# A change to a kernel

A Trainium2 kernel in Tile for eight cores. Each change is traced through the code before it is run; then its result is given, and at the end why.

## The inputs

From the reference program:

~~~python
D_MODEL = 2048
BATCH = 1
SEQ = 256
DEPTH = 2
HEAD_DIM = 128
A_HEADS = 6
A_HALF = HEAD_DIM // 2
A_WIDTH = A_HEADS * HEAD_DIM
B_HEADS = 6
B_WIDTH = B_HEADS * HEAD_DIM
B_Q_RANK = 512
B_KV_RANK = 256
IDX_HEADS = 16
IDX_DIM = 64
TOPK_MAX = 256
C_GROUPS = 4
C_GROUP_DIM = 128
C_WIDTH = C_GROUPS * C_GROUP_DIM
CHUNK = 128
MIX_WIDTH = A_WIDTH + B_WIDTH + C_WIDTH
IN_SIZES = (A_WIDTH, A_WIDTH, A_WIDTH, B_Q_RANK, B_KV_RANK, IDX_DIM, IDX_HEADS, C_WIDTH, C_WIDTH)
IN_COLS = sum(IN_SIZES)
MEM_LEN = 256
X_HEADS = 4
X_DIM = 128
FFN_HIDDEN = ((-(-8 * D_MODEL // 3) + 255) // 256) * 256
REL_BUCKETS = 32
REL_MAX_DIST = 128
REL_HEADS = A_HEADS + B_HEADS
Q_BLOCK = 128
EPS = 1e-6
kernel_name = "hybrid_diffattn_dsa_gmlp_block"
_drawn_inputs = setup_float32
def setup_float32(seed: int = 0) -> dict:
    key = jax.random.key(0)
    ks = iter(jax.random.split(key, 40))
    f32 = jnp.float32
    def nrm(shape, scale):
        return jax.random.normal(next(ks), shape, f32) * scale
    def gain(shape):
        return 1.0 + 0.05 * jax.random.normal(next(ks), shape, f32)
    L = DEPTH
    return {
        "x": nrm((BATCH, SEQ, D_MODEL), 1.0),
        "mem": nrm((BATCH, MEM_LEN, D_MODEL), 1.0),
        "rel_bias": nrm((REL_BUCKETS, REL_HEADS), 0.5),
        "mix_pre_g": gain((L, D_MODEL)),
        "mix_post_g": gain((L, D_MODEL)),
        "w_in": nrm((L, D_MODEL, IN_COLS), D_MODEL ** -0.5),
        "w_out": nrm((L, MIX_WIDTH, D_MODEL), MIX_WIDTH ** -0.5),
        "a_lambda": nrm((L, 4, A_HALF), 0.1),
        "a_sub_g": gain((L, HEAD_DIM)),
        "b_cq_g": gain((L, B_Q_RANK)),
        "b_ckv_g": gain((L, B_KV_RANK)),
        "b_w_uq": nrm((L, B_Q_RANK, B_HEADS, HEAD_DIM), B_Q_RANK ** -0.5),
        "b_w_qidx": nrm((L, B_Q_RANK, IDX_HEADS, IDX_DIM), B_Q_RANK ** -0.5),
        "b_w_uk": nrm((L, B_KV_RANK, B_HEADS, HEAD_DIM), B_KV_RANK ** -0.5),
        "b_w_uv": nrm((L, B_KV_RANK, B_HEADS, HEAD_DIM), B_KV_RANK ** -0.5),
        "c_ln_g": gain((L, C_WIDTH)),
        "c_ln_b": nrm((L, C_WIDTH), 0.02),
        "c_w_s": nrm((L, C_GROUPS, CHUNK, CHUNK), CHUNK ** -0.5),
        "c_b_s": 1.0 + nrm((L, C_GROUPS, CHUNK), 0.1),
        "x_pre_g": gain((L, D_MODEL)),
        "x_post_g": gain((L, D_MODEL)),
        "mem_g": gain((L, D_MODEL)),
        "x_wq": nrm((L, D_MODEL, X_HEADS, X_DIM), D_MODEL ** -0.5),
        "x_wkv": nrm((L, D_MODEL, 2, X_HEADS, X_DIM), D_MODEL ** -0.5),
        "x_wo": nrm((L, X_HEADS, X_DIM, D_MODEL), (X_HEADS * X_DIM) ** -0.5),
        "f_pre_g": gain((L, D_MODEL)),
        "f_post_g": gain((L, D_MODEL)),
        "f_w_gu": nrm((L, D_MODEL, 2, FFN_HIDDEN), D_MODEL ** -0.5),
        "f_w_down": nrm((L, FFN_HIDDEN, D_MODEL), FFN_HIDDEN ** -0.5),
    }
def setup_float32(seed=0):
    import zlib
    import numpy as np
    out = dict(_drawn_inputs(seed))
    spreads = {}
    factors = {'c_ln_g': 2.936, 'c_ln_b': 6.375, 'b_ckv_g': 3.322}
    for name, (base, spread) in spreads.items():
        noise = np.random.default_rng([zlib.crc32(name.encode()), seed]).standard_normal(out[name].shape)
        drawn = base * np.exp(spread * noise) if base else spread * noise
        out[name] = __import__('jax').numpy.asarray(drawn.astype(out[name].dtype))
    for name, factor in factors.items():
        out[name] = (out[name] * factor).astype(out[name].dtype)
    return out
def setup_inputs():
    return {k: jnp.asarray(v).astype(jnp.bfloat16) for k, v in setup_float32(0).items()}
~~~

## The kernel

This version passes the check below. Parts that the changes do not touch are left out, as marked.

~~~python
import math
import numpy as np
import concourse.bass as bass
from concourse import mybir
F32 = mybir.dt.float32
F16 = mybir.dt.float16
I32 = mybir.dt.int32
BF = mybir.dt.bfloat16
ALU = mybir.AluOpType
ACTF = mybir.ActivationFunctionType
AX = mybir.AxisListType
GROUPS = [list(range(8))]
NEG = -1.0e30
EPS = 1e-6
GC1 = 0.044715
GC0 = math.sqrt(2.0 / math.pi)
def input_shard_spec():
    ax = ("core_a", "core_b", "hbm")
    return {
        "x": (None, ax, None),
        "mem": (None, ax, None),
        "w_out": (None, None, ax),
        "f_w_gu": (None, None, None, ax),
        "f_w_down": (None, ax, None),
        "x_wkv": (None, None, "core_a", ("core_b", "hbm"), None),
    }
def _bucket_table():
    u = np.arange(512)
    dist = 255 - u
    n = np.maximum(dist, 0)
    nf = np.maximum(n, 1).astype(np.float32)
    large = 16 + (np.log(nf / np.float32(16)) / np.float32(math.log(8.0)) * np.float32(16)).astype(np.int32)
    b = np.where(n < 16, n, np.minimum(large, 31))
    oh = np.zeros((32, 512), np.float32)
    oh[b, u] = 1.0
    neg = np.zeros((12, 512), np.float32)
    neg[:, dist < 0] = NEG
    return oh, neg
def kernel(tc, ins, outs):
# ... lines 40 to 42 left out
    V, A, GP = nc.vector, nc.scalar, nc.gpsimd
# ... lines 44 to 67 left out
    LB = 32 * 513 + 512
    LA = 128 * 513 + 512
    tabB = nc.dram_tensor("tabB", [6, LB], BF)
    tabA = nc.dram_tensor("tabA", [1, LA], BF)
    import contextlib
    with contextlib.ExitStack() as es:
# ... lines 74 to 78 left out
        s1 = es.enter_context(tc.sbuf_pool(name="s1", bufs=1))
        pp = es.enter_context(tc.psum_pool(name="pp", bufs=8))
        def ps(dt=F32):
            return pp.tile([128, 512 if dt == F32 else 1024], dt, tag="ps", name="ps", bufs=7)
        def pl_():
            return pp.tile([128, 512], F32, tag="pl", name="pl", bufs=1)
        def mm(o, l, r, start, stop):
            nc.tensor.matmul(o, l, r, start=start, stop=stop)
        def chain(o, terms):
            n = len(terms)
            for i, (l, r) in enumerate(terms):
                mm(o, l, r, i == 0, i == n - 1)
        def PR(P2):
            return ((0, 0), (0, 1), (1, 0)) if P2 == 2 else ((0, 0),)
        xown = s1.tile([32, 2048], BF, tag="nrec", name="xown")
        sync.dma_start(out=xown[:], in_=ins["x"][0])
        identf = cst.tile([128, 128], F32, name="identf")
        sync.dma_start(out=identf[:], in_=d_id[:, :])
        g0 = s1.tile([32, 128], BF, tag="g0", name="g0")
        sync.dma_start(out=g0[:], in_=ins["mix_pre_g"][:, :].rearrange("l (r p) -> (l r) p", p=128))
        identb = cst.tile([128, 128], BF, name="identb")
        V.tensor_copy(identb[:], identf[:])
        identh = cst.tile([128, 128], F16, name="identh")
        GP.tensor_copy(identh[:], identf[:])
        def ones_tile(val, name, dt=F32):
            t = cst.tile([128, 128], dt, name=name)
            GP.memset(t[:], val)
            return t
# ... lines 107 to 109 left out
        onesr = cst.tile([1, 128], F32, name="onesr")
        GP.memset(onesr[:], 1.0)
        epsr = cst.tile([1, 32], F32, name="epsr")
        GP.memset(epsr[:], EPS)
        junk = cst.tile([1, 32], F32, name="junk")
        A.square(junk[:], epsr[:])
        def warm(rhs, n):
            p = ps()
            for _ in range(n):
                mm(p[:, 0:256], identb[:], rhs, True, True)
        G = cst.tile([128, 256], F32, name="G")
        GO = dict(mix_pre=(0, 16), mix_post=(32, 16), x_pre=(64, 16), x_post=(96, 16), cq=(128, 4), ckv=(136, 2), lng=(140, 4), lnb=(148, 4), sub=(156, 1),
                  f_pre=(160, 16), f_post=(192, 16), mem=(224, 16))
        def gcol(l, name):
            o, K = GO[name]
            return G[:, o + l * K:o + (l + 1) * K]
        def bg(l, name):
            return gcol(l, name).unsqueeze(2).broadcast_to([128, GO[name][1], 32])
        def load_win(l):
            w = w2.tile([128, 16, 618], BF, name=f"win{l}", offset=0)
# ... lines 130 to 132 left out
            def ld(c0, n, off, ks=(0, 8)):
                for k0 in ks:
                    sync.dma_start(out=w[:, k0:k0 + 8, c0:c0 + n],
                                   in_=wi[k0 * 128:(k0 + 8) * 128, bass.ds(off, n)].rearrange("(k p) c -> p k c", p=128))
            def first(i):
                if i == 0:
                    ld(256, 128, toff)
                else:
                    ld(512, 64, pid * 64 + 3664)
                    ld(576, 42, pid * 42 + 2816)
            def rest(i, after, ks=(0, 8)):
                c0, off = ((0, h * 128), (128, h * 128 + 768), (384, h * 128 + 1536))[i]
                if after is not None:
                    for k0 in ks:
                        gate(w[0:1, k0, c0:c0 + 1], after)
                ld(c0, 128, off, ks)
            return w, first, rest
        def load_b1(l, after):
            qx = w2.tile([128, 4, 1024], BF, name=f"qx{l}", offset=25920)
            if after is not None:
                gate(qx[0:1, 0, 0:1], after)
            sync.dma_start(out=qx[:], in_=ins["b_w_qidx"][l].rearrange("(k p) g d -> p k (g d)", p=128))
            return qx
        def load_uk(l, after):
            uk = w2.tile([128, 2, 768], BF, name=f"uk{l}", offset=34112)
            if after is not None:
                gate(uk[0:1, 0, 0:1], after)
            sync.dma_start(out=uk[:], in_=ins["b_w_uk"][l].rearrange("(k p) h d -> p k (h d)", p=128))
            return uk, w2.tile([128, 6, 256], BF, name=f"ukT{l}", offset=40256)
        def load_uq(l, after):
            uq = w2.tile([128, 4, 768], BF, name=f"uq{l}", offset=19776)
            if after is not None:
                gate(uq[0:1, 0, 0:1], after)
            sync.dma_start(out=uq[:], in_=ins["b_w_uq"][l].rearrange("(k p) h d -> p k (h d)", p=128))
            return uq
        def load_uv(l, after):
            uv = w2.tile([128, 2, 768], BF, name=f"uv{l}", offset=37184)
            if after is not None:
                gate(uv[0:1, 0, 0:1], after)
            sync.dma_start(out=uv[:], in_=ins["b_w_uv"][l].rearrange("(k p) h d -> p k (h d)", p=128))
            return uv
        def make_ukT(uk, ukT):
            for q, pt in enumerate((ps(BF), ps(BF))):
                for hh in range(3):
                    for rb in range(2):
                        nc.tensor.transpose(pt[:, (hh * 2 + rb) * 128:(hh * 2 + rb + 1) * 128], uk[:, rb, (q * 3 + hh) * 128:(q * 3 + hh + 1) * 128], identb[:])
                yield lambda q=q, pt=pt: A.copy(ukT[:, q * 3:q * 3 + 3, :].rearrange("p h r -> p (h r)"), pt[:, 0:768])
        def load_out(l, after):
            w = wp.tile([128, 16, 256], BF, tag="wout", name="wout")
            if after is not None:
                gate(w[0:1, 0, 0:1], after)
            sync.dma_start(out=w[:], in_=ins["w_out"][l].rearrange("(k p) c -> p k c", p=128))
            return w
        def load_wkv(l, after):
            w = wp.tile([128, 16, 128], BF, tag="wkv", name="wkv")
            if after is not None:
                gate(w[0:1, 0, 0:1], after)
            sync.dma_start(out=w[:], in_=ins["x_wkv"][l].rearrange("(k p) a b e -> p k (a b e)", p=128))
            return w
        def load_x(l, g0, g1, g2):
            wq = big.tile([128, 16, 512], BF, tag="xg", name="wq")
            wo = big.tile([128, 4, 2048], BF, tag="wo", name="wo")
# ... lines 195 to 206 left out
        def gate(dst, src):
            GP.tensor_copy(dst, src)
        def load_f(l, after):
            gu = []
            for q in range(4):
                g = w2.tile([128, 4, 1408], BF, name=f"gu{l}_{q}", offset=q * 11264)
                gate(g[0:1, 0, 0:1], after)
                sync.dma_start(out=g[:], in_=ins["f_w_gu"][l, q * 512:(q + 1) * 512].rearrange("(k p) c f -> p k (c f)", p=128))
                gu.append(g)
            return gu
        def load_d(l, after):
            d0 = big.tile([128, 4, 2048], BF, tag="wo", name="dn0")
            gate(d0[0:1, 0, 0:1], after)
            gate(d0[0:1, 2, 0:1], after)
            for k0 in (0, 2):
                sync.dma_start(out=d0[:, k0:k0 + 2, :], in_=ins["f_w_down"][l, k0 * 128:k0 * 128 + 256, :].rearrange("(k p) d -> p k d", p=128))
            d1 = big.tile([128, 2, 2048], BF, tag="mBg", name="dn1")
            gate(d1[0:1, 0, 0:1], after)
            gate(d1[0:1, 1, 0:1], after)
            sync.dma_start(out=d1[:, 0, :], in_=ins["f_w_down"][l, 512:640, :])
            sync.dma_start(out=d1[0:64, 1, :], in_=ins["f_w_down"][l, 640:704, :])
            return d0, d1
        class Block:
            def __init__(self, dsts):
                self.cm = tc.collective(replica_groups=GROUPS, shared_outs=[d for d in dsts], sems=len(dsts))
                self.cc = self.cm.__enter__()
                self.left = list(self.cc.sems)
            def _do(self, dst, src, **kw):
                r = self.left.pop(0)
                inc = self.cc.remote_dma_broadcast_einops(dst, src, remote_sem=r, **kw)
                self.cc.wait_inc(r, inc, acquire=[dst])
            def gather(self, dst, src):
                self._do(dst, src, repeat="R p f -> S p R f")
            def a2a(self, dst, src):
                self._do(dst, src, rearrange="R p S f -> S p R f")
            def close(self):
                assert not self.left
                self.cm.__exit__(None, None, None)
        def rpow_ops(out_, x, V=V):
            n = x.shape[-1]
            y = st.tile([128, 32], F32, tag="nwt_y", name="nwt_y", bufs=4)[:, 0:n]
            a = st.tile([128, 32], F32, tag="nwt_a", name="nwt_a", bufs=4)[:, 0:n]
            b = st.tile([128, 32], F32, tag="nwt_b", name="nwt_b", bufs=4)[:, 0:n]
            K, S1, S2, S3 = -0.8854068918443446, 2.962670158893355, 3.4810908023523335, 2.45271783684787
            ops = [lambda: V.tensor_scalar(out=y.bitcast(I32), in0=x.bitcast(I32), scalar1=-0.5, scalar2=float(0x5F1FFFF9), op0=ALU.mult, op1=ALU.add)]
            if V is GP:
                ops += [lambda: GP.tensor_tensor(out=a, in0=y, in1=y, op=ALU.mult),
                        lambda: GP.tensor_tensor(out=a, in0=a, in1=x, op=ALU.mult),
                        lambda: GP.tensor_scalar(out=b, in0=a, scalar1=K, scalar2=S1, op0=ALU.mult, op1=ALU.add),
                        lambda: GP.tensor_tensor(out=b, in0=b, in1=a, op=ALU.mult),
                        lambda: GP.tensor_scalar(out=b, in0=b, scalar1=K, scalar2=S2, op0=ALU.mult, op1=ALU.add),
                        lambda: GP.tensor_tensor(out=b, in0=b, in1=a, op=ALU.mult),
                        lambda: GP.tensor_scalar(out=b, in0=b, scalar1=K, scalar2=S3, op0=ALU.mult, op1=ALU.add),
                        lambda: GP.tensor_tensor(out=out_, in0=b, in1=y, op=ALU.mult)]
            else:
                ops += [lambda: V.scalar_tensor_tensor(out=a, in0=y, scalar=K, in1=y, op0=ALU.mult, op1=ALU.mult),
                        lambda: V.tensor_tensor(out=a, in0=a, in1=x, op=ALU.mult),
                        lambda: V.scalar_tensor_tensor(out=b, in0=a, scalar=S1, in1=a, op0=ALU.add, op1=ALU.mult),
                        lambda: V.scalar_tensor_tensor(out=b, in0=b, scalar=S2, in1=a, op0=ALU.add, op1=ALU.mult),
                        lambda: V.scalar_tensor_tensor(out=out_, in0=b, scalar=S3, in1=y, op0=ALU.add, op1=ALU.mult)]
            return ops
        def rpow(out_, x):
            for f in rpow_ops(out_, x):
                f()
        def rms_sum(src3, ones):
            K = src3.shape[1]
            p = ps()
            mm(p[:, 0:32], onesr[:], epsr[:], True, False)
            sq = s1.tile([128, 16, 32], F32, tag="sq", name="sq")
            red = st.tile([128, 2, 32], F32, tag="red", name="red")
            nh = 2 if K == 16 else 1
            for i in range(nh):
                a, b = i * K // nh, (i + 1) * K // nh
                A.square(sq[:, a:b, :], src3[:, a:b, :])
                V.tensor_reduce(out=red[:, i, :], in_=sq[:, a:b, :].rearrange("p k t -> p t k"), axis=AX.X, op=ALU.add)
                mm(p[:, 0:32], ones[:], red[:, i, :], False, i == nh - 1)
            return p
        def rms_scale(src3, ones):
            p = rms_sum(src3, ones)
            r = st.tile([128, 32], F32, tag="rsc", name="rsc", bufs=3)
            rpow(r[:], p[:, 0:32])
            return r
        def bt(r, K):
            return r[:].unsqueeze(1).broadcast_to([128, K, 32])
        def norm_split(src3, l, gname, s16, P2, E=None):
            for ops in norm_phases(src3, l, gname, s16, P2, E):
                for f in ops:
                    f()
        def norm_phases(src3, l, gname, s16, P2, E=None, E2=None, RP=None):
            u = s1.tile([128, 16, 32], F32, tag="u", name="u")
            (E or GP).tensor_tensor(out=u[:], in0=src3, in1=bg(l, gname), op=ALU.mult)
            p = rms_sum(src3, ones2048)
            r = st.tile([128, 32], F32, tag="rsc", name="rsc", bufs=3)
            if RP is None:
                yield rpow_ops(r[:], p[:, 0:32])
            else:
                yield
                ms_ = st.tile([128, 32], F32, tag="rms", name="ms_", bufs=1)
                A.copy(ms_[:], p[:, 0:32])
                yield rpow_ops(r[:], ms_[:], RP)
            E2 = E2 or V
            E2.tensor_tensor(out=s16[:, 0], in0=u[:], in1=bt(r, 16), op=ALU.mult)
            if P2 == 2:
                w = s1.tile([128, 16, 32], F32, tag="dx", name="u2")
                (GP if E2 is GP else E or GP).tensor_tensor(out=w[:], in0=u[:], in1=bt(r, 16), op=ALU.mult)
                E2.tensor_sub(s16[:, 1], w[:], s16[:, 0])
        class Residual:
            def __init__(self, l, gname, E=None):
                self.l, self.gname, self.E = l, gname, E or GP
                self.u = s1.tile([128, 16, 32], F32, tag="u", name="u")
                self.sq = s1.tile([128, 16, 32], F32, tag="sq", name="sq")
                self.red = st.tile([128, 2, 32], F32, tag="red", name="red")
            def half(self, i, d):
                g = gcol(self.l, self.gname)[:, 8 * i:8 * i + 8].unsqueeze(2).broadcast_to([128, 8, 32])
                self.E.tensor_tensor(out=self.u[:, 8 * i:8 * i + 8], in0=d, in1=g, op=ALU.mult)
                A.square(self.sq[:, 8 * i:8 * i + 8], d)
                V.tensor_reduce(out=self.red[:, i, :], in_=self.sq[:, 8 * i:8 * i + 8].rearrange("p k t -> p t k"), axis=AX.X, op=ALU.add)
            def finish(self, h):
                self.p = ps()
                mm(self.p[:, 0:32], onesr[:], epsr[:], True, False)
                for i in range(2):
                    mm(self.p[:, 0:32], ones2048[:], self.red[:, i, :], False, i == 1)
                r = st.tile([128, 32], F32, tag="rsc", name="rsc", bufs=3)
                rpow(r[:], self.p[:, 0:32])
                for i in (0, 8):
                    V.tensor_tensor(out=self.u[:, i:i + 8], in0=self.u[:, i:i + 8], in1=bt(r, 8), op=ALU.mult)
                    V.tensor_add(h[:, i:i + 8], h[:, i:i + 8], self.u[:, i:i + 8])
        def split_ps(dst, p, P2, scale=None):
            if scale is None:
                A.copy(dst(0), p)
                if P2 == 2:
                    V.tensor_sub(dst(1), p, dst(0))
            else:
                A.mul(dst(0), p, scale)
                if P2 == 2:
                    V.scalar_tensor_tensor(out=dst(1), in0=p, scalar=scale, in1=dst(0), op0=ALU.mult, op1=ALU.subtract)
        def softmax(p_ps, rows, n, e):
            m = st.tile([128, 2], F32, tag="sm_m", name="sm_m")
            V.tensor_reduce(out=m[0:rows, 0:1], in_=p_ps, axis=AX.X, op=ALU.max, negate=True)
            A.activation(e, p_ps, ACTF.Exp, bias=m[0:rows, 0:1], accum_out=m[0:rows, 1:2])
            r = st.tile([128, 1], F32, tag="sm_r", name="sm_r")
            V.reciprocal(r[0:rows, :], m[0:rows, 1:2])
            return r
        def ident_for(dt):
            return identf if dt == F32 else identh
        h = cst.tile([128, 16, 32], F32, name="h")
        memT = cst.tile([128, 16, 32], F32, name="memT")
        def to_T(src, dst):
            pt = ps(BF)
            for k in range(16):
                nc.tensor.transpose(pt[:, k * 32:(k + 1) * 32], src[:, k * 128:(k + 1) * 128], identb[0:32, 0:32])
            V.tensor_copy(dst[:], pt[:, 0:512].rearrange("p (k t) -> p k t", k=16))
        to_T(xown, h)
        pt = ps(BF)
        nc.tensor.transpose(pt[:, 0:32], g0[:], identb[0:32, 0:32])
        V.tensor_copy(G[:, 0:32], pt[:, 0:32])
        W = {}
        W["win"], win_first, W["win_rest"] = load_win(0)
        win_first(0)
        g_pid = GP.partition_id()
        gA = s1.tile([128, 128], BF, tag="gA", name="gA")
        gB = s1.tile([128, 128], BF, tag="gB", name="gB")
        full = dict(mix_post="mix_post_g", x_pre="x_pre_g", x_post="x_post_g", cq="b_cq_g", ckv="b_ckv_g", lng="c_ln_g", lnb="c_ln_b", sub="a_sub_g",
                    f_pre="f_pre_g", f_post="f_post_g", mem="mem_g")
        for tl, base, names in ((gB, 160, ("mem", "f_pre", "f_post")), (gA, 32, ("mix_post", "x_pre", "x_post", "cq", "ckv", "lng", "lnb", "sub"))):
            for n in names:
                o, K = GO[n]
                sync.dma_start(out=tl[o - base:o - base + 2 * K, :], in_=ins[full[n]][:, :].rearrange("l (r p) -> (l r) p", p=128))
        memown = s1.tile([32, 2048], BF, tag="vh", name="memown")
        sync.dma_start(out=memown[:], in_=ins["mem"][0])
        rb_b = s1.tile([32, 16], BF, name="rb_b")
        GP.dma_start(out=rb_b[:, 0:12], in_=ins["rel_bias"][:, :])
        GP.dma_start(out=rb_b[:, 12:13], in_=ins["rel_bias"][:, bass.ds(g_pid % 6, 1)])
        ohf = s1.tile([32, 512], F32, tag="cvc", name="ohf")
        GP.dma_start(out=ohf[:], in_=d_tab[:, 0:512])
        negt = s1.tile([32, 512], F32, tag="osend", name="negt")
        GP.dma_start(out=negt[:], in_=d_tab[:, 512:1024])
        cc32 = cst.tile([128, 304], F32, name="cc32")
        GP.dma_start(out=cc32[:], in_=d_cc[bass.ds(g_pid, 1), :, :].rearrange("o p f -> (o p) f"))
        cd32 = s1.tile([32, 640], F32, tag="mh", name="cd32")
        GP.dma_start(out=cd32[:], in_=d_cd[bass.ds(g_pid, 1), :, :].rearrange("o p f -> (o p) f"))
        lamt = s1.tile([128, 8, 64], BF, tag="at", name="lamt")
        GP.dma_start(out=lamt[:], in_=ins["a_lambda"][:, :, :].rearrange("l a d -> (l a d)").partition_broadcast(128))
        trow = (g_pid & 3) * 32
        ws = s1.tile([32, 8, 128], BF, tag="ck", name="ws")
        GP.dma_start(out=ws[:], in_=ins["c_w_s"][:, :, bass.ds(trow, 32), :].rearrange("l g t s -> t (l g) s"))
        bs = s1.tile([128, 8, 32], BF, tag="bs", name="bs")
        def small_prep():
            for tl, base, n in ((gB, 160, 96), (gA, 32, 126)):
                pt = ps(BF)
                nc.tensor.transpose(pt[:, 0:n], tl[0:n, :], identb[0:n, 0:n])
                V.tensor_copy(G[:, base:base + n], pt[:, 0:n])
            to_T(memown, memT)
            CT["e4"] = cc32[:, 0:256].rearrange("p (a b) -> p a b", a=2)
            CT["sel"] = cc32[:, 256:288]
            CT["hm"] = cc32[:, 288:304]
            cb = cst.tile([32, 640], BF, name="cb")
            A.copy(cb[:], cd32[:])
            CT["caus"] = cb[:, 0:256]
            CT["chm"] = cb[:, 256:512]
            CT["rep"] = cb[:, 512:640]
        def bias_tables():
            ohb = s1.tile([32, 512], BF, tag="acc", name="ohb")
            GP.tensor_copy(ohb[:], ohf[:])
            pt = ps()
            mm(pt[0:6, :], rb_b[:, 6:12], ohb[:], True, True)
            tB = s1.tile([6, 512], BF, tag="work", name="tB")
            V.tensor_add(tB[:], pt[0:6, :], negt[0:6, :])
            pt = ps()
            mm(pt[0:1, :], rb_b[:, 12:13], ohb[:], True, True)
            tA = s1.tile([1, 512], BF, tag="kidT", name="tA")
            V.tensor_add(tA[:], pt[0:1, :], negt[0:1, :])
            return tA, tB
        def bias_load(tA, tB):
            sync.dma_start(out=tabB[:, 0:32 * 513].rearrange("h (i u) -> h i u", u=513)[:, :, 0:512],
                           in_=tB[:].unsqueeze(1).broadcast_to([6, 32, 512]))
            sync.dma_start(out=tabA[:, 0:128 * 513].rearrange("h (i u) -> h i u", u=513)[:, :, 0:512],
                           in_=tA[:].unsqueeze(1).broadcast_to([1, 128, 512]))
        def bias_read():
            biasB = cst.tile([128, 2, 256], BF, name="biasB")
            boff = 255 - pid * 32
            for hh in range(6):
                sync.dma_start(out=biasB[(hh % 4) * 32:(hh % 4) * 32 + 32, hh // 4, :],
                               in_=tabB[hh, bass.ds(boff, 32 * 512)].rearrange("(i u) -> i u", u=512)[:, 0:256])
            biasA = cst.tile([128, 2, 256], BF, name="biasA")
            for t in range(2):
                o = 255 - 128 * t
                sync.dma_start(out=biasA[:, t, :], in_=tabA[0, o:o + 128 * 512].rearrange("(i u) -> i u", u=512)[:, 0:256])
            return biasA, biasB
        def prep_scalars():
            res = []
            wm2 = s1.tile([32, 2, 4, 2, 128], BF, tag="vh", name="wm2")
            lp = s1.tile([128, 4, 64], F32, tag="lp", name="lp")
            V.tensor_tensor(out=lp[:], in0=lamt[:, 0:8:2, :], in1=lamt[:, 1:8:2, :], op=ALU.mult)
            ls = s1.tile([128, 4], F32, tag="ls", name="ls")
            V.tensor_reduce(out=ls[:], in_=lp[:], axis=AX.X, op=ALU.add)
            le = s1.tile([128, 4], F32, tag="le", name="le")
            A.activation(le[:], ls[:], ACTF.Exp)
            for l in range(2):
                lam_init = 0.8 - 0.6 * math.exp(-0.3 * l)
                nlam = cst.tile([128, 1], F32, name=f"nlam{l}")
                V.scalar_tensor_tensor(out=nlam[:], in0=le[:, 2 * l + 1:2 * l + 2], scalar=-lam_init, in1=le[:, 2 * l:2 * l + 1], op0=ALU.add, op1=ALU.subtract)
                subg = cst.tile([128, 1], F32, name=f"subg{l}")
                V.tensor_scalar(out=subg[:], in0=gcol(l, "sub"), scalar1=1.0 - lam_init, scalar2=None, op0=ALU.mult)
                wm = wm2[:, l]
                for hf in range(2):
                    V.tensor_tensor(out=wm[:, :, hf, :], in0=ws[:, 4 * l:4 * l + 4], in1=CT["chm"][:, hf * 128:(hf + 1) * 128].unsqueeze(1).broadcast_to([32, 4, 128]), op=ALU.mult)
                res.append((nlam, subg, wm))
            return res
        def prep_spatial(pre):
            wmTs = []
            pt = ps(BF)
            for l in range(2):
                nlam, subg, wm = pre[l]
                for g in range(4):
                    for hf in range(2):
                        o = l * 256 + (hf * 4 + g) * 32
                        nc.tensor.transpose(pt[:, o:o + 32], wm[:, g, hf, :], identb[0:32, 0:32])
            for l in range(2):
                wmT = cst.tile([128, 2, 4, 32], BF, name=f"wmT{l}")
                A.copy(wmT[:].rearrange("p a g t -> p (a g t)"), pt[:, l * 256:(l + 1) * 256])
                wmTs.append(wmT)
            yield
            pt = ps()
            for l in range(2):
                wmT = wmTs[l]
                for hf in range(2):
                    mm(pt[:, l * 128:(l + 1) * 128], ones1[:], wmT[:, hf].rearrange("p g t -> p (g t)"), hf == 0, hf == 1)
            for l in range(2):
                nlam, subg, wm = pre[l]
                wmT = wmTs[l]
                Z = cst.tile([128, 4, 32], F32, name=f"Z{l}")
                V.tensor_tensor(out=Z[:], in0=pt[:, l * 128:(l + 1) * 128].rearrange("p (g t) -> p g t", g=4), in1=bg(l, "lnb"), op=ALU.mult)
                V.tensor_add(Z[:], Z[:], bs[:, 4 * l:4 * l + 4])
                PREP[l] = (nlam, subg, wmT, Z)
        CT = {}
        win_first(1)
        def load_bs(after):
            gate(bs[0:1, 0, 0:1], after)
            for q in range(8):
                sync.dma_start(out=bs[:, q, :], in_=ins["c_b_s"][q // 4, q % 4, bass.ds((pid & 3) * 32, 32)].partition_broadcast(128))
        def gelu_ops(dst, x, shape):
            n = int(np.prod(shape[1:]))
            t1 = s1.tile([128, 128], F32, tag="ge1", name="ge1")
            t2 = s1.tile([128, 128], F32, tag="ge2", name="ge2")
            v1 = t1[0:shape[0], 0:n]
            v2 = t2[0:shape[0], 0:n]
            if len(shape) == 3:
                v1 = v1.rearrange("p (a b) -> p a b", a=shape[1])
                v2 = v2.rearrange("p (a b) -> p a b", a=shape[1])
            return [lambda: A.square(v1, x),
                    lambda: V.tensor_scalar(out=v1, in0=v1, scalar1=GC1, scalar2=1.0, op0=ALU.mult, op1=ALU.add),
                    lambda: V.tensor_tensor(out=v1, in0=v1, in1=x, op=ALU.mult),
                    lambda: A.activation(v2, v1, ACTF.Tanh, scale=GC0),
                    lambda: V.scalar_tensor_tensor(out=v1, in0=v2, scalar=1.0, in1=x, op0=ALU.add, op1=ALU.mult),
                    lambda: V.tensor_scalar(out=dst, in0=v1, scalar1=0.5, scalar2=None, op0=ALU.mult)]
        def gelu(dst, x, shape):
            for f in gelu_ops(dst, x, shape):
                f()
        def mem_norm(l):
            P2 = 2 if l == 0 else 1
            mh = s1.tile([128, 2, 16, 32], F16, tag="mh", name="mh")
            return mh, norm_phases(memT[:], l, "mem", mh, P2, V, GP if l == 0 else V, GP if l == 0 else None)
        def mem_send(P2, p, kva, blk, kvs):
            split_ps(lambda a: kvs[:, a, :], p[:, 0:256], P2)
            if P2 == 2:
                blk.gather(kva[:].rearrange("p r a m -> p r (a m)"), kvs[:].rearrange("p a m -> p (a m)"))
            else:
                blk.gather(kva[:, :, 0, :], kvs[:, 0, :])
        def mem_T(P2, kva):
            for hh in range(4):
                pt = ps(F16)
                for a in range(P2):
                    for b in range(2):
                        nc.tensor.transpose(pt[:, (a * 2 + b) * 128:(a * 2 + b + 1) * 128], kva[:, 4 + hh, a, b * 128:(b + 1) * 128], identh[:])
                A.copy(kva[:, 4 + hh, 0:P2, :].rearrange("p a m -> p (a m)"), pt[:, 0:256 * P2])
        PREP = [None, None]
        mh = None
        for l in range(2):
            P2 = 2 if l == 0 else 1
            SD = F32 if l == 0 else F16
            if l == 0:
                win, win_rest = W["win"], W["win_rest"]
            else:
                win, win_first, win_rest = load_win(l)
                win_first(0)
                win_first(1)
            if l == 0:
                mcm = es.enter_context(contextlib.ExitStack())
                mcm.enter_context(tc.manual_schedule(engines={mybir.EngineType.PE, mybir.EngineType.DVE, mybir.EngineType.Activation, mybir.EngineType.Pool}))
            xs = st.tile([128, 2, 16, 32], F16, tag="xsrc", name="xs")
            norm_split(h[:], l, "mix_pre", xs, 2, V if l == 0 else None)
            xg = big.tile([128, 2, 8, 16, 32], F16, tag="xg", name="xg")
            mg = big.tile([128, 2, 8, 16, 32], F16, tag="wo", name="mg")
            trec = s1.tile([128, 8, 32], F32, tag="trec", name="trec")
            nrec = s1.tile([128, 8, 2, 106], F32, tag="nrec", name="nrec")
            kva = cst.tile([128, 8, 2, 256], F16, name="kva", tag="kva")
            mA = big.tile([128, 8, 2, 256], F16, tag="mA", name="mA")
            mCg = big.tile([128, 8, 2, 4, 32], F16, tag="mCg", name="mCg")
            mBg = big.tile([128, 8, 2, 6, 32], F16, tag="mBg", name="mBg")
            orec = s1.tile([128, 8, 2, 32], F32, tag="orec", name="orec")
            blk = Block([xg[:], xg[:], trec[:], nrec[:]] + [mg[:]] * P2 + [mBg[:], mCg[:], mA[:], kva[:], orec[:]])
            for a in range(2):
                blk.gather(xg[:, a].rearrange("p r k t -> p r (k t)"), xs[:, a].rearrange("p k t -> p (k t)"))
            warm(xs[:, 0, 0:8, :], 8 if l == 0 else 20)
            g_hi = xg[0:1, 0, 0, 0, 0:1]
            qx = load_b1(l, g_hi if l == 0 else None)
            if l == 0:
                small_prep()
                tA_, tB_ = bias_tables()
            def projp(p, c0, M, a, ks=range(16)):
                for k in ks:
                    mm(p[0:M, 0:256], win[:, k, c0:c0 + M], xg[:, a, :, k, :], a == 0 and k == 0, a == 1 and k == 15)
            if l == 0:
                win_rest(0, g_hi)
                uk, ukT = load_uk(0, g_hi)
                PRE = prep_scalars()
            pT, pn = ps(), ps()
            for p_, c0, M in ((pT, 256, 128), (pn, 512, 106)) if l == 0 else ((pn, 512, 106), (pT, 256, 128)):
                projp(p_, c0, M, 0)
            projp(pn, 512, 106, 1)
            nT = s1.tile([128, 256], F32, tag="nT", name="nT")
            A.copy(nT[0:106, :], pn[0:106, 0:256])
            projp(pT, 256, 128, 1, range(4))
            pn2 = ps()
            for tt in range(2):
                nc.tensor.transpose(pn2[:, tt * 106:(tt + 1) * 106], nT[0:106, tt * 128:(tt + 1) * 128], identf[0:106, 0:106])
            projp(pT, 256, 128, 1, range(4, 16))
            tsend = s1.tile([128, 8, 32], F32, tag="mAs", name="tsend")
            if l == 0:
                mh, mph = mem_norm(0)
                next(mph)
                psp = prep_spatial(PRE)
            cqn = s1.tile([128, 4, 32], F32, tag="cqn", name="cqn")
            cqs = s1.tile([128, 2, 4, 32], F16, tag="cqs", name="cqs")
            nsend = s1.tile([128, 2, 106], F32, tag="nsend", name="nsend")
            cvr = s1.tile([128, 2, 64], F32, tag="mCs", name="cvr")
            pn3 = pn2[:, 0:212].rearrange("p (a f) -> p a f", a=2)
            A.copy(cvr[:], pn3[:, :, 0:64])
            V.tensor_copy(nsend[:, :, 0:42], pn3[:, :, 64:106])
            go = gelu_ops(nsend[:, :, 42:106], cvr[:], [128, 2, 64])
            for f in go[0:4]:
                f()
            A.copy(tsend[:].rearrange("p s t -> p (s t)"), pT[:, 0:256])
            if l == 0:
                next(psp)
            blk.a2a(trec[:], tsend[:])
            for f in go[4:]:
                f()
            blk.gather(nrec[:].rearrange("p r a f -> p r (a f)"), nsend[:].rearrange("p a f -> p (a f)"))
            g_n = nsend[0:1, 0, 42:43] if l == 0 else None
            if l == 0:
                load_bs(g_n)
            else:
                uk, ukT = load_uk(1, None)
                win_rest(0, None)
            uq = load_uq(l, g_n)
            win_rest(1, g_n)
            if l == 0:
                gate(tA_[0:1, 0:1], tA_[0:1, 0:1])
                bias_load(tA_, tB_)
            win_rest(2, g_n)
            uv = load_uv(l, g_n)
            if l == 0:
                biasA, biasB = bias_read()
            if l == 0:
                wkv = load_wkv(l, g_n)
                wout = load_out(l, nrec[0:1, 0, 0, 0:1])
            else:
                wkv, wout = W["wkv"], W["wout"]
            AD = F32 if l == 0 else F16
# ... lines 618 to 620 left out
            def fill(p_, c0, n):
                for _ in range(min(n, len(todo[c0]))):
                    a, k = todo[c0].pop(0)
                    mm(p_[:, 0:256], win[:, k, c0:c0 + 128], xg[:, a, :, k, :], a == 0 and k == 0, a == P2 - 1 and k == 15)
# ... lines 625 to 628 left out
            sqq = s1.tile([128, 16, 32], F32, tag="sq", name="sqq")
            redq = st.tile([128, 2, 32], F32, tag="red", name="redq")
# ... lines 631 to 636 left out
            gcu = s1.tile([128, 4, 32], F32, tag="gcu", name="gcu")
# ... lines 638 to 643 left out
            qi = s1.tile([128, 8, 32], F32, tag="qi", name="qi")
            A.copy(qi[:].rearrange("p j t -> p (j t)"), pidx[:, 0:256])
            kid = s1.tile([128, 2, 2, 64], F32, tag="kid", name="kid")
            V.tensor_copy(kid[:, :, :, 0:38], nrec[:, 6, :, 4:42].unsqueeze(2).broadcast_to([128, 2, 2, 38]))
            V.tensor_copy(kid[:, :, :, 38:64], nrec[:, 7, :, 0:26].unsqueeze(2).broadcast_to([128, 2, 2, 26]))
            cat = s1.tile([128, 2, 256], F32, tag="cat", name="cat")
# ... lines 650 to 664 left out
            wpr = s1.tile([128, 16], F32, tag="wpr", name="wpr")
            V.tensor_tensor(out=wpr[:], in0=pw[:, 0:16], in1=CT["hm"], op=ALU.mult)
            kidT = s1.tile([128, 256], F32, tag="kidT", name="kidT")
            V.tensor_copy(kidT[:], pk2)
            prq = pidx[:, 256:288]
            mm(prq[:, 0:32], onesr[:], epsr[:], True, False)
            mm(prq[:, 0:32], ones512[:], redq[:, 0, :], False, True)
            fill(pq, 0, 4)
            wrow = s1.tile([128, 2, 2], F32, tag="wrow", name="wrow")
            V.tensor_reduce(out=wrow[:], in_=wpr[:].rearrange("p (h j par) -> p par h j", h=2, j=4), axis=AX.X, op=ALU.add)
            cs = st.tile([128, 2], F32, tag="cs", name="cs")
            for tt in range(2):
                cj = st.tile([128, 256], F32, tag="sm_s", name="cj")
                A.activation(cj[:], cat[:, tt, :], ACTF.Square, accum_out=cs[:, tt:tt + 1])
            csum = s1.tile([128, 2], F32, tag="csum", name="csum")
            nmean = s1.tile([128, 2], F32, tag="nmean", name="nmean")
            b3 = s1.tile([128, 2], F32, tag="b3", name="b3")
            nb = s1.tile([128, 2], F32, tag="nb", name="nb")
            cval = [nrec[:, :, tt, 42:106] for tt in range(2)]
            def c_junk():
                return s1.tile([128, 8, 64], F32, tag="cvc", name="cjk")
# ... lines 686 to 689 left out
            for half in range(2):
                for par in range(2):
                    b0 = par * 64
                    mm(pds[(half, par)][:, 0:256], qi[b0:b0 + 64, half * 4:half * 4 + 4, :], kidT[b0:b0 + 64, :], True, True)
            fill(pq, 0, 32)
            qA = s1.tile([128, 256], AD, tag="qA", name="qA")
            V.tensor_scalar(out=cs[:], in0=cs[:], scalar1=1.0 / 256, scalar2=EPS, op0=ALU.mult, op1=ALU.add)
            rq = st.tile([128, 32], F32, tag="rsc", name="rsc", bufs=3)
# ... lines 698 to 700 left out
            rqs = st.tile([128, 32], F32, tag="rqs", name="rqs")
# ... lines 702 to 704 left out
            for par in range(2):
                rl = s1.tile([128, 256], F32, tag=("pT", "ol0")[par], name="rl")
                A.activation(rl[:], pds[(1, par)][:, 0:256], ACTF.Relu)
                ac = s1.tile([128, 256], F32, tag=("atT", "acc")[par], name="ac")
# ... lines 709 to 717 left out
            ck = s1.tile([128, 2, 2, 256], F16, tag="ck", name="ck")
# ... lines 719 to 730 left out
            qb = s1.tile([128, 2, 192], F16, tag="qb", name="qb")
# ... lines 732 to 736 left out
            qlf = s1.tile([128, 2, 192], F32, tag="qlf", name="qlf")
            ql = s1.tile([128, 2, 2, 192], F16, tag="ql", name="ql")
            kA = s1.tile([128, 256], AD, tag="kA", name="kA")
            work = s1.tile([32, 256], F32, tag="work", name="work")
            mx = s1.tile([32, 8, 8], F32, tag="mx", name="mx")
            cur = psc[0:32, 0:256]
            def a_logits(t, m):
                n = 128 * (t + 1)
                p = ps()
                mm(p[:, 0:n], identb[:], biasA[:, t, 0:n], True, False)
                mm(p[:, 0:n], qA[m * 64:(m + 1) * 64, t * 128:(t + 1) * 128], kA[m * 64:(m + 1) * 64, 0:n], False, True)
                return p
            rows_of = (128, 64)
            vh = s1.tile([128, 2, 2, 512], F16, tag="vh", name="vh")
            for i in range(8):
                if i == 1:
# ... lines 753 to 759 left out
                    ckT = s1.tile([128, 2, 2, 256], F16, tag="ckT", name="ckT")
                    for a in range(P2):
                        p = ps(F16)
                        for rb in range(2):
                            for tt in range(2):
                                nc.tensor.transpose(p[:, (rb * 2 + tt) * 128:(rb * 2 + tt + 1) * 128], ck[:, a, tt, rb * 128:(rb + 1) * 128], identh[:])
                        A.copy(ckT[:, a].rearrange("p b s -> p (b s)"), p[:, 0:512])
                    if l == 1:
                        A.copy(kA[:], pk[:, 0:256])
# ... lines 769 to 775 left out
                if i in (2, 3):
                    rb = i - 2
                    V.scalar_tensor_tensor(out=qlf[:, rb].rearrange("p (h t) -> p h t", t=32), in0=pql[:, rb * 192:(rb + 1) * 192].rearrange("p (h t) -> p h t", t=32),
                                           scalar=gcol(l, "ckv")[:, rb:rb + 1], in1=bt(rqs, 6), op0=ALU.mult, op1=ALU.mult)
                if i == 3:
                    A.copy(ql[:, 0], qlf[:])
                    if P2 == 2:
                        GP.tensor_sub(ql[:, 1], qlf[:], ql[:, 0])
                    for tt in range(2):
                        A.activation(c_junk()[:], cval[tt], ACTF.Square, bias=nmean[:, tt:tt + 1], accum_out=b3[:, tt:tt + 1])
# ... lines 786 to 789 left out
                if i < 7:
                    V.match_replace(out=work[:], in_to_replace=mx[:, i, :], in_values=cur, imm_value=-3.0e38)
                    cur = work[:]
            seln = s1.tile([32, 256], BF, tag="seln", name="seln")
            V.tensor_scalar(out=seln[:], in0=psc[0:32, 0:256], scalar1=mx[:, 7, 7:8], scalar2=NEG, op0=ALU.is_lt, op1=ALU.mult)
# ... lines 795 to 798 left out
            for sel in (pairs[0:2], pairs[2:3]):
                for rt in range(2):
# ... lines 801 to 804 left out
                    for a, b in sel:
                        for rb in range(2):
                            mm(p[0:rows, 0:256], ql[:, a, rb, rt * 128:rt * 128 + rows], ckT[:, b, rb, :], False, False)
            if l == 0:
                fill(pk, 128, 32)
                A.copy(kA[:], pk[:, 0:256])
            else:
                fill(pv, 384, 16)
                vT = s1.tile([128, 256], AD, tag="nT", name="vT")
                A.copy(vT[:], pv[:, 0:256])
                vA = s1.tile([128, 2, 128], AD, tag="vA", name="vA")
# ... lines 816 to 819 left out
            cvcs = [s1.tile([128, 512], F32, tag=("cvc", "u")[tt], name="cvc") for tt in range(2)]
# ... lines 821 to 834 left out
            def sm_max(p_ps, rows):
                m = st.tile([128, 2], F32, tag="sm_n", name="sm_n", bufs=8)
                V.tensor_reduce(out=m[0:rows, 0:1], in_=p_ps, axis=AX.X, op=ALU.max, negate=True)
                return m
            nlam, subg = PRE[l][0:2]
            at = s1.tile([128, 2, 256], SD, tag="at", name="at")
            eps_a = st.tile([128, 2], F32, tag="epsa", name="eps_a")
            def a_max(t):
                n = 128 * (t + 1)
                return [sm_max(pa[(t, m)][:, 0:n], 128) for m in range(2)]
            def a_exp(t, m2):
                n = 128 * (t + 1)
                es_ = []
                for m in range(2):
                    e = st.tile([128, 256], F32, tag=f"ea{m}", name="ea")
                    A.activation(e[:, 0:n], pa[(t, m)][:, 0:n], ACTF.Exp, bias=m2[m][:, 0:1], accum_out=m2[m][:, 1:2])
                    es_.append(e)
                return es_
            def a_comb(t, m2, es_):
                n = 128 * (t + 1)
                r2 = st.tile([128, 1], F32, tag="r2", name="r2")
                V.reciprocal(r2[:], m2[1][:, 1:2])
                V.tensor_scalar(out=r2[:], in0=r2[:], scalar1=nlam[:, 0:1], scalar2=m2[0][:, 1:2], op0=ALU.mult, op1=ALU.mult)
                V.scalar_tensor_tensor(out=at[:, t, 0:n], in0=es_[1][:, 0:n], scalar=r2[:, 0:1], in1=es_[0][:, 0:n], op0=ALU.mult, op1=ALU.add)
                V.scalar_tensor_tensor(out=eps_a[:, t:t + 1], in0=m2[0][:, 1:2], scalar=EPS, in1=m2[0][:, 1:2], op0=ALU.mult, op1=ALU.mult)
# ... lines 860 to 868 left out
            for rt in range(2):
                rows = rows_of[rt]
                e = st.tile([128, 256], F32, tag="eb", name="eb")
                A.activation(e[0:rows, :], plg[rt][0:rows, 0:256], ACTF.Exp, bias=ms[rt][0:rows, 0:1], accum_out=ms[rt][0:rows, 1:2])
                es_b.append(e)
            for rt in range(2):
                rows = rows_of[rt]
                e = es_b[rt]
                r_ = st.tile([128, 1], F32, tag="sm_r", name="sm_r")
                V.reciprocal(r_[0:rows, :], ms[rt][0:rows, 1:2])
                e2 = e if SD == F32 else st.tile([128, 256], F16, tag="eb2", name="eb2")
# ... lines 880 to 889 left out
            pT_ = s1.tile([128, 2, 2, 192], F16, tag="pT", name="pT")
# ... lines 891 to 908 left out
            atT = s1.tile([128, 384], SD, tag="atT", name="atT")
            def at_T():
                nc.tensor.transpose(pA[:, 128:256], at[:, 1, 0:128], idt[:])
                nc.tensor.transpose(pA[:, 256:384], at[:, 1, 128:256], idt[:])
                nc.tensor.transpose(pA[:, 0:128], at[:, 0, 0:128], idt[:])
# ... lines 914 to 922 left out
            y = s1.tile([128, 4, 32], F32, tag="y", name="y")
# ... lines 924 to 926 left out
            mCs = s1.tile([128, 2, 4, 32], F16, tag="mCs", name="mCs")
# ... lines 928 to 931 left out
            ol = [s1.tile([128, 2, 192], F16, tag=f"ol{rb}", name="ol") for rb in range(2)]
# ... lines 933 to 938 left out
            mBs = s1.tile([128, 2, 6, 32], F16, tag="nsend", name="mBs")
            split_ps(lambda a: mBs[:, a].rearrange("p h t -> p (h t)"), pUV[:, 0:192], P2)
            blk.gather(mBg[:, :, 0:P2].rearrange("p r a k t -> p r (a k t)"), mBs[:, 0:P2].rearrange("p a k t -> p (a k t)"))
            if l == 0:
                vT = s1.tile([128, 256], AD, tag="nT", name="vT")
                A.copy(vT[:], pv[:, 0:256])
                vA = s1.tile([128, 2, 128], AD, tag="vA", name="vA")
# ... lines 946 to 955 left out
            def kvf(n):
                for _ in range(min(n, len(kvt))):
                    mm(mem_kv_p[:, 0:256], *kvt.pop(0))
            oq = st.tile([128, 256], F32, tag="sm_s", name="oq")
            oss = st.tile([128, 2], F32, tag="oss", name="oss")
            oN = st.tile([128, 256], SD, tag="ea0", name="oN")
# ... lines 962 to 964 left out
            def proj(gi):
                grp = [(k, a) for k in ((12, 13, 14, 15), (6, 7, 8, 9, 10, 11), (0, 1, 2, 3, 4, 5))[gi] for a in range(P2)]
                for j in range(2):
                    for n, (k, a) in enumerate(grp):
                        rhs = mA[:, k, a, :] if k < 6 else (mBg[:, :, a, k - 6, :] if k < 12 else mCg[:, :, a, k - 12, :])
                        mm(pj[j][:, 0:256], wout[:, k, j * 128:(j + 1) * 128], rhs, gi == 0 and n == 0, gi == 2 and n == len(grp) - 1)
# ... lines 971 to 982 left out
            mAs = s1.tile([128, 2, 256], F16, tag="mAs", name="mAs")
# ... lines 984 to 988 left out
            osend = s1.tile([128, 8, 2, 32], F32, tag="osend", name="osend")
            kvs = s1.tile([128, 2, 256], F16, tag="acc", name="kvs")
# ... lines 991 to 1006 left out
            hs = st.tile([128, 2, 16, 32], F16, tag="xsrc", name="hs")
# ... lines 1008 to 1017 left out
            qx_ = s1.tile([128, 2, 128], F16, tag="cqn", name="qx_")
# ... lines 1019 to 1022 left out
            e = st.tile([128, 256], F32, tag="eb", name="ex")
            r_ = softmax(pl[:, 0:256], 128, 256, e[:])
            e2 = e if SD == F32 else st.tile([128, 256], F16, tag="eb2", name="ex2")
# ... lines 1026 to 1029 left out
            pxT = s1.tile([128, 2, 2, 128], F16, tag="kid", name="pxT")
# ... lines 1031 to 1034 left out
            os_ = s1.tile([128, 2, 128], F16, tag="cqs", name="os_")
# ... lines 1036 to 1047 left out
            fs = st.tile([128, 2, 16, 32], F16, tag="xsrc", name="fs")
            norm_split(h[:], l, "f_pre", fs, P2)
            fg = big.tile([128, 2, 8, 16, 32], F16, tag="xg", name="fg")
            NC = 8 if l == 0 else 4
            RD = F32 if l == 0 else F16
            CH = 16 // NC
            precs = []
            t8 = cst.tile([128, 4, 8, CH, 32], RD, name="prec8", tag="kva")
            precs += [t8[:, i] for i in range(4)]
            if NC == 8:
                t4 = big.tile([128, 2, 8, CH, 32], RD, name="prec4", tag="mCg")
                precs += [t4[:, i] for i in range(2)]
                precs += [s1.tile([128, 8, CH, 32], RD, tag=tg, name="prec2")[:] for tg in ("cat", "ck")]
# ... lines 1061 to 1068 left out
            aT = big.tile([128, 6, 2, 256], F16, tag="mA", name="aT")
            for i in range(6):
                M = 128 if i < 5 else 64
# ... lines 1072 to 1081 left out
                th = st.tile([128, 256], F32, tag="ea0", name="th")
# ... lines 1083 to 1088 left out
            dsum = s1.tile([128, 16, 32], F32, tag="dx", name="dsum")
            res = Residual(l, "f_post")
            waiting = []
            def dsum_step():
                q, prec = waiting.pop(0)
                V.tensor_reduce(out=dsum[:, q * CH:(q + 1) * CH, :].rearrange("p k t -> p (k t)"), in_=prec.rearrange("p r k t -> p (k t) r"), axis=AX.X, op=ALU.add)
                if (q + 1) * CH in (8, 16):
                    i = (q + 1) * CH // 8 - 1
                    res.half(i, dsum[:, 8 * i:8 * i + 8])
            for q4 in range(16 // CH):
                part = s1.tile([128, 8, CH, 32], RD, tag=("osend", "orec")[q4 % 2], name="part")
                pds = [ps() for _ in range(CH)]
                for ig in (range(0, 5), range(5, 6)):
                    for kk in range(CH):
                        d = q4 * CH + kk
                        for i in ig:
                            M = 128 if i < 5 else 64
# ... lines 1106 to 1118 left out
        hb = s1.tile([32, 2048], BF, tag="vh", name="hb")
        hg = w2.tile([32, 2, 8, 1024], BF, name="hg", offset=0)
# ... lines 1121 to 1134 left out
~~~

## The check

Each version is built for the chip and then run in the instruction-level simulator with its race detector on. The run must end, and the outputs must be finite and agree with the reference within bounds. A version can fail by a data race, a semaphore race, a deadlock, NaN or inf, wrong values, a read of memory that it has not written, or a refusal by the build. The simulator fills memory that was never written with NaN and refuses most reads of bytes that still belong to an earlier tile. Tile gives a tile its slot at its first write; tiles of one tag take their slots in the order in which the code first writes them, while other ready work may be reordered; a deadlock over slots is found when the kernel is built.

## Change 1, to the kernel above

~~~diff
--- before.py
+++ after.py
@@ -410,11 +410,11 @@
             GP.tensor_copy(ohb[:], ohf[:])
             pt = ps()
             mm(pt[0:6, :], rb_b[:, 6:12], ohb[:], True, True)
-            tB = s1.tile([6, 512], BF, tag="work", name="tB")
+            tB = s1.tile([6, 512], BF, tag="tB", name="tB")
             V.tensor_add(tB[:], pt[0:6, :], negt[0:6, :])
             pt = ps()
             mm(pt[0:1, :], rb_b[:, 12:13], ohb[:], True, True)
-            tA = s1.tile([1, 512], BF, tag="kidT", name="tA")
+            tA = s1.tile([1, 512], BF, tag="tA", name="tA")
             V.tensor_add(tA[:], pt[0:1, :], negt[0:1, :])
             return tA, tB
         def bias_load(tA, tB):
~~~

### Trace

1. Hunk lines, in order. `tB` ([6, 512] BF) moves in pool `s1` from tag "work" to a new tag "tB". `tA` ([1, 512] BF) moves from tag "kidT" to a new tag "tA". Names, shapes, dtypes, engines, PSUM tiles and indices are unchanged.

2. Is either new tag already used in `s1`? The printed tags include "work", "kidT", "pT" and "atT", but neither "tA" nor "tB". Each new tag therefore gets its own slot, because `s1` has `bufs=1`.

3. Who writes the tiles before they are read? `V.tensor_add(tB[:], pt[0:6, :], negt[0:6, :])` writes 512 columns on 6 partitions. `V.tensor_add(tA[:], pt[0:1, :], ...)` writes 512 on one. The DMAs in `bias_load` read exactly those ranges. For trip h=0, i=0, u runs 0..511; the middle and last rows i=16 and i=31 repeat the same source through a broadcast. `gate(tA_[0:1, 0:1], tA_[0:1, 0:1])` copies one already written element onto itself on GpSimd, in SBUF. This closes on the two `tensor_add` lines.

4. Do the old tags lose an ordering that they need? With tB gone, "work" is first written by `V.match_replace(out=work[:], ...)` at i=0. Its first read is at i=1, through `cur = work[:]`; trips 3 and 6 read the previous trip's output, and i=7 writes nothing. "kidT" is first written by `V.tensor_copy(kidT[:], pk2)`, all 256 columns, before the matmul reads `kidT[b0:b0 + 64, :]`. Neither needs old bytes. The former wait of these writers for the `bias_load` DMAs protected only the shared slot, which is no longer shared. The DRAM order from `bias_load` to `bias_read` concerns `tabA` and `tabB`, unchanged.

5. Is each operand legal? The adds are still VectorE with one PSUM and one SBUF input at partition 0 and an SBUF output. Nothing new there.

6. What does it cost in space? "work" must still hold [32, 256] F32 = 1024 bytes, and "kidT" [128, 256] F32 = 1024, so neither shrinks. Each new slot is 512 x 2 = 1024 bytes, reserved on every partition. Growth is 2048 bytes. Is there that much room?

7. Bytes in `s1` before the change. nrec 6784, g0 256, sq/u/dx 6144, gA/gB 512, vh 4096, cvc 2048, osend 2048, mh 2560, at 2048, ck 2048, bs 512: 29056. acc/work/kidT/lp 4096, ge1/ge2 1024, trec 1024, orec 2048, nT/mAs 2048, cqn/cqs 1024, nsend 848, mCs 512, gcu 512: 42192. qi/kid 2048, cat 2048, qA/kA 2048, pT 1536, ol0 1024, ol1 768, atT 1536, qb 768, qlf/ql 3072, mx 256, ckT 2048, seln 512, vA 1024, y 512: 61392. Tiny tiles add about 176: 61568.

8. Other pools. `w2` reaches 3 x 11264 + 11264 = 45056. `wp` at one buffer has 8192 + 4096 = 12288. `big` at one buffer has xg 16384, wo 16384, mA 8192, mCg 4096, mBg 8192 (dn1): 53248. `cst` printed tiles come to 21712, with kva 8192 the largest; ones1, ones512 and ones2048 add about 1280: 22992.

9. `st` buffering: the loop over rt appends two live "eb" tiles to `es_b` before reading them, so its default must be at least 2. Then xsrc 4096, nwt 1536, rsc 384, red 512, rms 128, sm_s/ea0/ea1/eb 8192, eb2 1024, rqs 256 and about 170 of tiny tiles: about 16300.

10. Total before: 45056 + 12288 + 53248 + 22992 + 61568 + 16300 = 211452. The Trainium skill's SBUF page gives 224 KiB active less 16 KiB of descriptor scratch, about 208 KiB or 212992 bytes. About 1540 remain. After the change the sum is 213500, some 508 over. The pool declarations (lines 74 to 78) and the ones tiles (107 to 109) are left out, so buffer counts and the exact edge are partly inferred; unseen tiles or padding would only raise the sum.

11. Could pools free space in time? `s1` is entered on the ExitStack and its tags keep their slots throughout, so the one-time tables would occupy their 2 KiB in both layers.

12. Weighing: dataflow, ordering and operands stay sound. The one fault found is space: about 1.5 KiB free against 2 KiB asked, met at build time before anything runs. The inferred pool sizes leave real doubt, but the forecast is a refusal by the build for lack of SBUF.

Verdict before the run: the build refuses it (chance of passing: 36 in 100).

### Result

The version was refused by the build.

~~~text
ValueError: Not enough space for pool "s1" with 62.28125 kb per partition, max_allocated=0 in MemoryType.SB. There was 60.90625 kb per partition left
Pool allocated at kernel.py:90
~~~

## Trying a fix

Step 12 found this fault. Pool "s1" wants 62.28125 kb, including the new 2048 bytes of tags "tA" and "tB"; 60.90625 kb was left. The excess is 1408 bytes. Sharing later tags with `lp`, `gA` and `gB` recovers 1024 + 256 + 256 = 1536.

~~~diff
--- before.py
+++ after.py
@@ -365,6 +365,6 @@
         win_first(0)
         g_pid = GP.partition_id()
-        gA = s1.tile([128, 128], BF, tag="gA", name="gA")
-        gB = s1.tile([128, 128], BF, tag="gB", name="gB")
+        gA = s1.tile([128, 128], BF, tag="y", name="gA")
+        gB = s1.tile([128, 128], BF, tag="gcu", name="gB")
         full = dict(mix_post="mix_post_g", x_pre="x_pre_g", x_post="x_post_g", cq="b_cq_g", ckv="b_ckv_g", lng="c_ln_g", lnb="c_ln_b", sub="a_sub_g",
                     f_pre="f_pre_g", f_post="f_post_g", mem="mem_g")
@@ -437,5 +437,5 @@
             res = []
             wm2 = s1.tile([32, 2, 4, 2, 128], BF, tag="vh", name="wm2")
-            lp = s1.tile([128, 4, 64], F32, tag="lp", name="lp")
+            lp = s1.tile([128, 4, 64], F32, tag="cat", name="lp")
             V.tensor_tensor(out=lp[:], in0=lamt[:, 0:8:2, :], in1=lamt[:, 1:8:2, :], op=ALU.mult)
             ls = s1.tile([128, 4], F32, tag="ls", name="ls")
~~~

The request falls to 60.78125 kb, 128 bytes under the limit, provided no left-out tile uses the three retired tags. The transposes in `small_prep` finish with `gA` and `gB`, and the reduction in `prep_scalars` finishes with `lp`, before the code first writes `y`, `gcu` or `cat`. The larger hosts keep their sizes, and `tA` and `tB` keep their own slots. A slot cycle or a hidden second fault looks unlikely; the thin margin weighs most. Chance of passing: 91 in 100.

The patched version passed the check.

The run confirms that three retired tags free enough room: with any one of them kept at its old size the pool would still be over, so no left-out tile of more than 128 bytes holds them. It was not run on a chip. The patch cures the fault and both tables keep their own slots. It gives up the separate slots of `lp`, `gA` and `gB`, so the first writes of `cat`, `y` and `gcu` now have to wait for their last reads. `g0` could likewise share a later tag.

## Why change 1 failed

In a `bufs=1` pool each distinct tag whose tiles pass neither `offset=` nor a `bufs=` of their own, as in `s1`, holds one slot for the pool's whole life, sized to its largest tile and reserved on all partitions. Before the change, `tB` and `tA` borrowed slots that `work` and `kidT` need anyway, and 640 bytes stayed spare. One new 1024-byte slot alone would already not fit.

On a chip. The build refuses this version, so no program exists and nothing reaches a chip.

The trace in hindsight. The forecast was right. Step 6 decided it with its growth, and steps 7 to 10 set that against the room left.

Step 7 is false in "Tiny tiles add about 176: 61568": with slots padded to 32 bytes the nine tiny tiles take 320 and nsend 864, which gives 61728, exactly what the message's request leaves without the two new slots. Step 10 is false in "About 1540 remain" and "some 508 over": 640 bytes remained and the overrun is 1408. Step 12 repeats "about 1.5 KiB free"; it was 0.625 KiB.

The pool declarations and the ones tiles in steps 8 to 10 rested on left-out lines, and the `st` depth on inference. Step 8 is also false in "`cst` printed tiles come to 21712": padded, the four `nlam` and `subg` tiles take 128 bytes instead of 16, which gives 21824. Step 9 is false in "about 170 of tiny tiles": padded, with `sm_n` at eight buffers and the other six printed tiny tags at the inferred two, they take 640. The message settles the room left for `s1`, though not each pool's share of the rest. The patched version's pass, with 128 bytes to spare, agrees with the padded count. Step 2 gives the wrong reason in "because `s1` has `bufs=1`": each new tag gets its own slot because its name is new, and `bufs=1` only makes that one slot.

To carry over. When a change gives tiles new tags in a nearly full SBUF pool, count for each new tag whose tiles pass no `offset=` as many full slots as its `bufs`, each on all partitions and padded to 32 bytes, and check whether the old tags' largest tiles still keep their slots.
